# A change to a kernel

A Trainium2 kernel in Tile for eight cores. Each change is traced through the code before it is run; then its result is given, and at the end why.

## The inputs

From the reference program:

~~~python
D_MODEL = 2048
BATCH = 1
SEQ = 256
DEPTH = 1
HEAD_DIM = 64
SWA_HEADS = 16
SWA_KV_HEADS = 2
SWA_WINDOW = 128
DSA_HEADS = 8
DSA_KV_RANK = 128
IDX_HEADS = 8
IDX_DIM = 64
DSA_TOPK_MAX = 256
QBLOCK = 128
RET_HEADS = 8
RET_CHUNK = 128
A_WIDTH = SWA_HEADS * HEAD_DIM
B_WIDTH = DSA_HEADS * HEAD_DIM
C_WIDTH = RET_HEADS * HEAD_DIM
MIX_WIDTH = A_WIDTH + B_WIDTH + C_WIDTH
MIX_COLS = (
    A_WIDTH, SWA_KV_HEADS * HEAD_DIM, SWA_KV_HEADS * HEAD_DIM,
    B_WIDTH, DSA_KV_RANK, IDX_HEADS * IDX_DIM, IDX_DIM, IDX_HEADS,
    C_WIDTH, C_WIDTH, C_WIDTH, C_WIDTH,
)
MIX_IN_WIDTH = sum(MIX_COLS)
MIX_SPLITS = [int(v) for v in np.cumsum(MIX_COLS)[:-1]]
D_FF = 5504
N_MOD = 9
EPS = 1e-6
kernel_name = "hymba_style_swa_dsa_retention_macaron"
_drawn_inputs = setup_float32
def setup_float32(seed: int = 0) -> dict:
    key = jax.random.key(0)
    ks = jax.random.split(key, 17)
    f32 = jnp.float32
    nrm = lambda k, shp, sc: jax.random.normal(k, shp, f32) * sc
    return {
        "x": nrm(ks[0], (BATCH, SEQ, D_MODEL), 1.0),
        "c": nrm(ks[1], (BATCH, D_MODEL), 1.0),
        "ada_w": nrm(ks[2], (DEPTH, D_MODEL, N_MOD * D_MODEL), 0.5 * D_MODEL ** -0.5),
        "ada_b": nrm(ks[3], (DEPTH, N_MOD * D_MODEL), 0.01),
        "norm_g": 1.0 + nrm(ks[4], (DEPTH, 6, D_MODEL), 0.05),
        "ffn1_w_in": nrm(ks[5], (DEPTH, D_MODEL, 2 * D_FF), D_MODEL ** -0.5),
        "ffn1_w_out": nrm(ks[6], (DEPTH, D_FF, D_MODEL), D_FF ** -0.5),
        "ffn2_w_in": nrm(ks[7], (DEPTH, D_MODEL, 2 * D_FF), D_MODEL ** -0.5),
        "ffn2_w_out": nrm(ks[8], (DEPTH, D_FF, D_MODEL), D_FF ** -0.5),
        "mix_w_in": nrm(ks[9], (DEPTH, D_MODEL, MIX_IN_WIDTH), D_MODEL ** -0.5),
        "mix_w_out": nrm(ks[10], (DEPTH, MIX_WIDTH, D_MODEL), MIX_WIDTH ** -0.5),
        "swa_sinks": nrm(ks[11], (DEPTH, SWA_HEADS), 1.0),
        "dsa_kv_norm": 1.0 + nrm(ks[12], (DEPTH, DSA_KV_RANK), 0.05),
        "dsa_w_uk": nrm(ks[13], (DEPTH, DSA_KV_RANK, DSA_HEADS, HEAD_DIM), DSA_KV_RANK ** -0.5),
        "dsa_w_uv": nrm(ks[14], (DEPTH, DSA_KV_RANK, DSA_HEADS, HEAD_DIM), DSA_KV_RANK ** -0.5),
        "ret_norm": 1.0 + nrm(ks[15], (DEPTH, C_WIDTH), 0.05),
    }
def setup_float32(seed=0):
    import zlib
    import numpy as np
    out = dict(_drawn_inputs(seed))
    spreads = {}
    factors = {}
    for name, (base, spread) in spreads.items():
        noise = np.random.default_rng([zlib.crc32(name.encode()), seed]).standard_normal(out[name].shape)
        drawn = base * np.exp(spread * noise) if base else spread * noise
        out[name] = __import__('jax').numpy.asarray(drawn.astype(out[name].dtype))
    for name, factor in factors.items():
        out[name] = (out[name] * factor).astype(out[name].dtype)
    return out
def setup_inputs():
    return {k: jnp.asarray(v).astype(jnp.bfloat16) for k, v in setup_float32(0).items()}
~~~

## The kernel

This version passes the check below. Parts that the changes do not touch are left out, as marked.

~~~python
import math
import numpy as np
import concourse.bass as bass
from concourse import mybir
dt = mybir.dt
Alu = mybir.AluOpType
Act = mybir.ActivationFunctionType
AX = mybir.AxisListType
BF = dt.bfloat16
F32 = dt.float32
MESH = ("core_a", "core_b", "hbm")
NEG = -1.0e30
EPS = 1e-6
FF = 688
WN = 704 + 688
def input_shard_spec():
    return {
        "x": (None, MESH, None),
        "c": (None, MESH),
        "ada_w": (None, MESH, None),
        "ffn1_w_out": (None, MESH, None),
        "ffn2_w_out": (None, MESH, None),
        "swa_sinks": (None, MESH),
        "ret_norm": (None, MESH),
    }
def _consts():
# ... lines 27 to 41 left out
    tok = (p[:, None] // 8 == np.arange(16)[None, :]).astype(np.float32)
    return tab, sel.reshape(128, 16), rep, tok
def kernel(tc, ins, outs):
    nc = tc.nc
    SYNC = mybir.DependencyInfo(mybir.DependencyClass.Sync, mybir.DependencyReason.DATA)
    G8 = [list(range(8))]
    tabn, seln, repn, tokn = _consts()
    import ml_dtypes
# ... lines 50 to 56 left out
    with es:
        cst = es.enter_context(tc.sbuf_pool(name="cst", bufs=1))
        wp = es.enter_context(tc.sbuf_pool(name="wp", bufs=1))
        tp = es.enter_context(tc.sbuf_pool(name="tp", bufs=1))
        pp = es.enter_context(tc.psum_pool(name="pp", bufs=8))
        def ps(name, dtype=F32):
            return pp.tile([128, 512 if dtype == F32 else 1024], dtype, name=name, tag="ps")
        def C(shape, dtype, name):
            return cst.tile(shape, dtype, name=name)
        def T(shape, dtype, name, bufs=1, tag=None):
            return tp.tile(shape, dtype, name=name, tag=tag or name, bufs=bufs)
        E = mybir.EngineType
        es.enter_context(tc.manual_schedule(engines={E.PE, E.Activation, E.DVE, E.Pool, E.SP}))
        nc.scalar.preload_act_table_set("natural_log_exp_and_others")
        xo = C([32, 2048], BF, "xo")
        nc.sync.dma_start(out=xo[:], in_=ins["x"][0])
        crow = C([2, 128], BF, "crow")
        nc.scalar.dma_start(out=crow[:], in_=ins["c"][0].rearrange("(k p) -> k p", p=128))
        idn = C([128, 128], BF, "idn")
        nc.scalar.dma_start(out=idn[:], in_=idn_d[:, :])
# ... lines 77 to 82 left out
        rep = C([128, 128], F32, "rep")
        tokm = C([128, 16], F32, "tokm")
        wuk = C([128, 128], BF, "wuk")
        nc.gpsimd.memset(wuk[:], 0.0)
        wuv = C([128, 512], BF, "wuv")
        last = {}
        loads = []
        hold = []
        BUDGET = [3.8]
        def load(out, in_, run=512):
            n = 1
            for d in in_.shape:
                n *= d
            us = n * 2 / 330e3 * (1 if run >= 512 else 2)
            i = nc.sync.dma_start(out=out, in_=in_)
            tot, j = us, len(loads) - 1
            while j >= 0 and tot + loads[j][1] <= BUDGET[0]:
                tot += loads[j][1]
                j -= 1
            if j >= 0:
                tc.add_manual_dep(i.ins, loads[j][0].ins.name, SYNC, reason="pace")
            if hold:
                tc.add_manual_dep(i.ins, hold.pop().ins.name, SYNC, reason="leave the queue to an exchange")
            loads.append((i, us))
            return i
        ada_v = ins["ada_w"][0].rearrange("(k p) n -> p k n", p=128)
        wa = [None] * 9
        def load_ada(n):
            w = wp.tile([128, 2, 2048], BF, name="wa", tag="wa", bufs=3)
            for h in range(2):
                for k in range(2):
                    load(w[:, k, 1024 * h:1024 * h + 1024], ada_v[:, k, 2048 * n + 1024 * h:2048 * n + 1024 * h + 1024])
            wa[n] = w
        def load_win(name, qs=range(8)):
            v = ins[name][0].rearrange("(k p) n -> p k n", p=128)
            out = []
            for q in qs:
                w = wp.tile([128, 2848], BF, name="wi", tag="wi", bufs=8)
                wv = w[:, 0:2 * WN].rearrange("p (k n) -> p k n", k=2)
                load(wv[:, :, 0:704], v[:, 2 * q:2 * q + 2, bass.ds(pid * FF, 704)])
                load(wv[:, :, 704:WN], v[:, 2 * q:2 * q + 2, bass.ds(pid * FF + 5504, FF)])
                out += [wv[:, 0], wv[:, 1]]
            return out
        def load_wout(name, eng):
            v = ins[name][0]
            out = [wp.tile([128, 2048], BF, name="wo", tag="wo", bufs=6) for _ in range(6)]
            if eng:
                eng.memset(out[0][0:64, :], 0.0)
            for h in range(2):
                for k in range(6):
                    lo = 64 if k == 0 else 0
                    n = min(128, FF - (128 * k - 64))
                    c = slice(1024 * h, 1024 * h + 1024)
                    load(out[k][lo:n, c], v[128 * k - 64 + lo:128 * k - 64 + n, c])
            return out
        wa[0], wa[1] = [wp.tile([128, 2, 2048], BF, name="wa", tag="wa", bufs=3) for _ in range(2)]
        def load_ada_half(h, parts=(0, 1), ks=range(2)):
            for n in parts:
                for k in ks:
                    load(wa[n][:, k, 1024 * h:1024 * h + 1024],
                         ada_v[:, k, 2048 * n + 1024 * h:2048 * n + 1024 * h + 1024])
        load_ada_half(0)
        pid = nc.sync.partition_id()
        win1 = load_win("ffn1_w_in", [0])
        BUDGET[0] = 3.8
        nc.sync.dma_start(out=rows[0:96, :], in_=ins["norm_g"][0].rearrange("s (k p) -> (s k) p", p=128))
        nc.sync.dma_start(out=brow[:], in_=ins["ada_b"][0].rearrange("(h n p) -> n h p", h=2, p=128))
        nc.sync.dma_start(out=rows[98:99, :], in_=ins["dsa_kv_norm"][:, :])
        nc.sync.dma_start(out=rows[99:100, 0:64], in_=ins["ret_norm"][:, :])
        load(tab[:], tab_d[bass.ds(pid, 1)].rearrange("a p f -> p (a f)"))
        BUDGET[0] = 3.0
        win1 += load_win("ffn1_w_in", [1])
        BUDGET[0] = 3.8
        win1 += load_win("ffn1_w_in", [2])
        load_ada_half(1)
        BUDGET[0] = 3.8
        win1 += load_win("ffn1_w_in", range(3, 8))
        wout1 = load_wout("ffn1_w_out", nc.gpsimd)
        load_ada(2)
        agA = C([128, 8, 512], BF, "agA")
        agB = C([128, 8, 512], BF, "agB")
        a2d = C([128, 4, 8, 128], BF, "a2d")
        a2s = C([128, 4, 8, 128], BF, "a2s")
        qld = C([128, 8, 32], BF, "qld")
        iqd = C([64, 8, 32], BF, "iqd")
        md = [C([128, 8, n], F32, "md%d" % i) for i, n in enumerate((8, 16, 16, 16, 16, 16))]
        md0 = [C([128, 8, 16], F32, "md0%d" % h) for h in range(2)]
        mds = [C([128, 8, 16], F32, "mds%d" % h) for h in range(2)]
        cc = es.enter_context(tc.collective(
            replica_groups=G8, sems=42,
            shared_outs=[agA[:], agB[:], a2d[:], qld[:], iqd[:]] + [m[:] for m in md[1:6] + md0 + mds]))
        semi = iter(range(42))
        def allgather(dst, src):
            s = cc.sems[next(semi)]
            inc = cc.remote_dma_broadcast_einops(dst, src, remote_sem=s, repeat="R p f -> S p R f")
            cc.wait_inc(s, inc, acquire=[dst])
        def alltoall(dst, src):
            s = cc.sems[next(semi)]
            inc = cc.remote_dma_broadcast_einops(dst, src, remote_sem=s, rearrange="R p S f -> S p R f")
            cc.wait_inc(s, inc, acquire=[dst])
        ones = C([128, 128], BF, "ones")
        nc.vector.memset(ones[:], 1.0)
        wrm = C([128, 512], BF, "wrm")
        nc.vector.memset(wrm[:], 0.0)
        epsc = C([128, 1], F32, "epsc")
        nc.vector.memset(epsc[:], EPS)
        cond = C([128, 2], BF, "cond")
        pc = ps("pc", BF)
        nc.tensor.transpose(pc[:, 0:2], crow[:], idn[0:2, 0:2])
        cs_ = C([128, 2], F32, "cs_")
        nc.scalar.activation(cs_[:], pc[:, 0:2], Act.Exp, scale=-1.0)
        nc.vector.tensor_scalar(cs_[:], cs_[:], 1.0, None, Alu.add)
        nc.vector.reciprocal(cs_[:], cs_[:])
        nc.vector.tensor_tensor(cond[:], cs_[:], pc[:, 0:2], Alu.mult)
        xT = C([128, 2, 16, 16], F32, "xT")
        pt = ps("ptx", BF)
        for k in range(16):
            nc.tensor.transpose(pt[:, 32 * k:32 * k + 32], xo[:, 128 * k:128 * k + 128], idn[0:32, 0:32])
        nc.vector.tensor_copy(xT[:], pt[:, 0:512].rearrange("p (k h t) -> p h k t", k=16, h=2))
        def rstd_of(src_ps, n, scale, name):
            l = T([128, n], F32, name + "_l", tag="rs_l%d" % n, bufs=2)
            r = T([128, n], F32, name + "_r", tag="rs_r%d" % n, bufs=2)
            nc.scalar.activation(l[:], src_ps, Act.Ln, bias=epsc[:], scale=scale)
            nc.scalar.activation(r[:], l[:], Act.Exp, scale=-0.5)
            return r
        def square(src, name, n=16):
            sq = T([128, 16 * n], BF, "sq", tag="sq%d" % n, bufs=2)
            nc.scalar.activation(sq[:], src, Act.Square)
            return sq
        def token_rstd(sq, name, n=16):
            p_ = ps("pst")
            v = sq[:].rearrange("p (h k t) -> p h k t", k=16, t=16)
            for k in range(16):
                nc.tensor.matmul(p_[:, 0:n], ones[:], v[:, :, k, :], start=(k == 0), stop=(k == 15))
            return rstd_of(p_[:, 0:n], n, 1.0 / 2048, name)
        r1 = token_rstd(square(xT[:].rearrange("p h k t -> p (h k t)"), "x", 32), "r1", 32)
        n1 = T([128, 16, 32], BF, "hown", bufs=2)
        def norm0(f):
            nc.vector.tensor_tensor(
                n1[:, 8 * f:8 * f + 8].rearrange("p k (h t) -> p h k t", h=2), xT[:, :, 8 * f:8 * f + 8],
                r1[:].rearrange("p (h t) -> p h t", h=2).unsqueeze(2).to_broadcast([128, 2, 8, 16]), Alu.mult)
            allgather(agA[:, :, 256 * f:256 * f + 256], n1[:, 8 * f:8 * f + 8].rearrange("p a b -> p (a b)"))
        norm0(0)
        nc.scalar.preload_act_table(Act.Silu)
        def mod_group(i, parts, act=False):
            n = 16 * len(parts)
            p_ = ps("pmod")
            for j, part in enumerate(parts):
                for t in range(16):
                    for k in range(2):
                        nc.tensor.matmul(p_[:, 16 * j + t:16 * j + t + 1], wa[part][:, k, 128 * t:128 * t + 128],
                                         cond[:, k:k + 1], start=(k == 0), stop=(k == 1))
            mp = C([128, n], F32, "mp%d" % i)
            last["mp%d" % i] = (nc.scalar.copy if act else nc.vector.tensor_copy)(mp[:], p_[:, 0:n])
            allgather(md[i][:], mp[:])
        def mod_sum(i, parts):
            n = 16 * len(parts)
            m = C([128, n], F32, "mod%d" % i)
            nc.vector.tensor_reduce(m[:], md[i][:].rearrange("p r c -> p c r"), AX.X, Alu.add)
            nc.vector.tensor_tensor(m[:], m[:], adab[:, 16 * parts[0]:16 * parts[0] + n], Alu.add)
            return [m[:, 16 * j:16 * j + 16] for j in range(len(parts))]
        def warm(n):
            if n:
                w_ = ps("pwarm")
                for _ in range(n):
                    nc.tensor.matmul(w_[:, 0:512], idn[:], wrm[:], start=True, stop=True)
        def pre_vec(sc, i, name):
            v = C([128, 16], F32, name)
            nc.vector.scalar_tensor_tensor(v[:], sc, 1.0, gains[:, 16 * i:16 * i + 16], Alu.add, Alu.mult)
            return v[:]
        def post_vec(gt, i, w, name):
            v = C([128, 16], F32, name)
            nc.vector.scalar_tensor_tensor(v[:], gt, w, gains[:, 16 * i:16 * i + 16], Alu.mult, Alu.mult)
            return v[:]
        def mod_half(h, parts, dst):
            p_ = ps("pmod")
            for j, n in enumerate(parts):
                if j:
                    yield
                for t in range(8):
                    for k in range(2):
                        c = 1024 * h + 128 * t
                        nc.tensor.matmul(p_[:, 8 * j + t:8 * j + t + 1], wa[n][:, k, c:c + 128], cond[:, k:k + 1],
                                         start=(k == 0), stop=(k == 1))
            mp = C([128, 16], F32, "mph%d%d" % (parts[0], h))
            (nc.vector.tensor_copy if parts[0] == 0 else nc.scalar.copy)(mp[:], p_[:, 0:16])
            allgather(dst[h][:], mp[:])
        def half_vecs(h, src, lo, gi):
            m = C([128, 2, 8], F32, "modh%d%d" % (lo, h))
            nc.vector.tensor_reduce(m[:].rearrange("p j t -> p (j t)"), src[h][:].rearrange("p r c -> p c r"),
                                    AX.X, Alu.add)
            nc.vector.tensor_tensor(
                m[:], m[:], adab[:, 16 * lo:16 * lo + 32].rearrange("p (j t) -> p j t", j=2)[:, :, 8 * h:8 * h + 8],
                Alu.add)
            a1 = C([128, 8], F32, "Ah%d%d" % (lo, h))
            nc.vector.scalar_tensor_tensor(a1[:], m[:, 1], 1.0, gains[:, 16 * gi + 8 * h:16 * gi + 8 * h + 8],
                                           Alu.add, Alu.mult)
            return m, a1
        def mod0(h):
            for _ in mod_half(h, (0, 1), md0):
                pass
        def scale0(h):
            m, a1 = half_vecs(h, md0, 0, 0)
            for k in range(8):
                v = agA[:, :, 256 * h + 32 * k:256 * h + 32 * k + 32]
                nc.vector.tensor_scalar(v, v, a1[:, k:k + 1], m[:, 0, k:k + 1], Alu.mult, Alu.add)
        mod0(0)
        norm0(1)
        warm(3)
        pt = ps("ptr", BF)
        nc.tensor.transpose(pt[:, 0:128], rows[:], idn[:])
        nc.tensor.transpose(pt[:, 128:200], brow[:, 0, :], idn[0:72, 0:72])
        nc.tensor.transpose(pt[:, 256:328], brow[:, 1, :], idn[0:72, 0:72])
        gains = C([128, 128], F32, "gains")
        adab = C([128, 144], F32, "adab")
        nc.vector.tensor_copy(gains[:], pt[:, 0:128])
        nc.vector.tensor_copy(adab[:].rearrange("p (h n) -> p h n", h=2),
                              pt[:, 128:384].rearrange("p (h n) -> p h n", h=2)[:, :, 0:72])
        warm(6)
        for n in (3, 4):
            load_ada(n)
        load(wuk[:, 64:128], ins["dsa_w_uk"][0].rearrange("r h d -> r (h d)")[:, bass.ds(pid * 64, 64)])
        load(snk[:], ins["swa_sinks"][:, :])
        load(sel[:].rearrange("p a b -> p (a b)"), sel_d[:, :])
        load(rep[:], rep_d[:, :])
        scale0(0)
        hT1 = agA
        act0 = C([128, 6, 256], BF, "act")
        nc.gpsimd.memset(act0[0:64, 0, :], 0.0)
        Dst = T([128, 256], F32, "Dst", tag="s0")
# ... lines 313 to 316 left out
        nc.gpsimd.tensor_scalar(m2_[:], Dst[:], 128.0, NEG, Alu.is_ge, Alu.mult)
        nc.gpsimd.tensor_tensor(Mst[:], Mst[:], m2_[:], Alu.add)
        swab = T([128, 2, 384], F32, "swab")
        alib = T([128, 2, 256], F32, "alib", tag="Wsc")
        Dd = T([128, 256], F32, "Dd")
        nc.gpsimd.iota(Dd[:], [[-1, 256]], base=0, channel_multiplier=0, allow_small_or_imprecise_dtypes=True)
        nc.gpsimd.tensor_scalar(Dd[:], Dd[:], tab[:, 4:5], None, Alu.add)
        Cm = C([128, 256], F32, "Cm")
        nc.gpsimd.tensor_scalar(Cm[:], Dd[:], 0.0, NEG, Alu.is_lt, Alu.mult)
# ... lines 326 to 330 left out
        for u in range(2):
            nc.vector.scalar_tensor_tensor(swab[:, u, 0:128], Dst[:, 128:256], tab[:, u:u + 1], Mst[:, 128:256],
                                           Alu.mult, Alu.add)
            nc.vector.scalar_tensor_tensor(swab[:, u, 128:384], Dst[:], tab[:, u:u + 1], Mst[:], Alu.mult, Alu.add)
            nc.vector.scalar_tensor_tensor(alib[:, u], Dd[:], tab[:, 2 + u:3 + u], Cm[:], Alu.mult, Alu.add)
        swb = [C([128, 2, 384], BF, "swb%d" % i) for i in range(2)]
        alb = [C([128, 2, 256], BF, "alb%d" % i) for i in range(2)]
# ... lines 338 to 351 left out
        def hk1(k):
            return agA[:, :, 32 * k:32 * k + 32]
        def hk(ag):
            v = ag[:].rearrange("p r (h k t) -> p r h k t", h=2, k=16)
            return lambda k: v[:, :, :, k, :]
        def tok_half(t, h):
            return t.rearrange("p (s h t) -> p h s t", s=8, h=2)[:, h]
        def ffn(h_of, win, wout, tail, pre_out=None, early=None, ksplit=0, at=5):
            pg = [ps("pg%d" % i) for i in range(6)]
            def mm(k, i, half=None):
                m = min(128, WN - 128 * i)
                o = pg[i // 2][0:m, 256 * (i % 2):256 * (i % 2) + 256]
                r = h_of(k)
                if half is not None:
                    o, r = tok_half(o, half), r[:, :, half]
                nc.tensor.matmul(o, win[k][:, 128 * i:128 * i + m], r,
                                 start=(k == 0 and i % 2 == 0 and not half), stop=(k == 15), skip_group_check=True)
            if ksplit:
                for k, half, lo, hi in ((0, 0, 0, 11), (1, 0, 0, 5), (0, 1, 0, 11), (1, 0, 5, 11), (1, 1, 0, 11)):
                    for i in range(lo, hi):
                        mm(k, i, half)
            for k in range(ksplit, 12):
                if k == at and early:
                    early()
                for i in range(11):
                    mm(k, i)
            for lo, hi in ((0, 2), (2, 4), (4, 6), (6, 8), (8, 11)):
                for k in range(12, 16):
                    for i in range(lo, hi):
                        mm(k, i)
            sg = T([128, 6, 256], BF, "sg")
            act = act0
            def fl(t):
                return t.rearrange("p a b -> p (a b)")
            for b in range(3):
                nc.scalar.activation(fl(sg[64:128, 2 * b:2 * b + 2]), pg[b][0:64, :], Act.Silu)
                n = 512 if b < 2 else 256
                nc.scalar.activation(fl(sg[0:64, 2 * b + 1:2 * b + 1 + n // 256]), pg[b][64:128, 0:n], Act.Silu)
            nc.scalar.preload_act_table_set("natural_log_exp_and_others")
            nc.vector.tensor_tensor(act[64:128, 0, :], sg[64:128, 0, :], pg[2][64:128, 256:512], Alu.mult)
            nc.vector.tensor_tensor(fl(act[:, 1:3]), fl(sg[:, 1:3]), pg[3][:], Alu.mult)
            nc.vector.tensor_tensor(fl(act[:, 3:5]), fl(sg[:, 3:5]), pg[4][:], Alu.mult)
            nc.vector.tensor_tensor(act[0:112, 5, :], sg[0:112, 5, :], pg[5][0:112, 0:256], Alu.mult)
            mi = [128, 128, 128, 128, 128, 112]
            if pre_out:
                pre_out()
            def part(ch, b, js, po):
                for k in range(6):
                    m = mi[k]
                    for j in js:
                        jt = 8 * (ch % 2) + 4 * b + j
                        nc.tensor.matmul(po[:, 128 * j:128 * j + 128], wout[k][0:m, 128 * jt:128 * jt + 128],
                                         tok_half(act[0:m, k, :], ch // 2), start=(j == 0 and k == 0), stop=(k == 5),
                                         skip_group_check=True)
            pipeline(part, tail)
        def evict_out(ch, b, po, act):
            o = a2s[:, ch].rearrange("p s (j t) -> p j s t", t=16)[:, 4 * b:4 * b + 4]
            i_ = po[:].rearrange("p (j s t) -> p j s t", j=4, s=8)
            last["evict"] = (nc.scalar.copy if act else nc.vector.tensor_copy)(o, i_)
        def send(ch, fs=slice(0, 128)):
            alltoall(a2d[:, ch, :, fs], a2s[:, ch, :, fs])
        def chunk(part, ch, mid=None, evict=(0, 1), halves=range(2)):
            for b in halves:
                po = ps("po")
                if b == 1 and mid:
                    part(ch, b, range(2), po)
                    mid()
                    part(ch, b, range(2, 4), po)
                else:
                    part(ch, b, range(4), po)
                evict_out(ch, b, po, evict[b])
                if ch == 3:
                    send(ch, slice(64 * b, 64 * b + 64))
            if b and ch < 3:
                send(ch)
        def sum8(ch, py, first=True):
            for fs in (slice(0, 64), slice(64, 128)) if ch == 3 else (slice(0, 128),):
                for r in range(8):
                    nc.tensor.matmul(py[:, fs], idn[:], a2d[:, ch, r, fs], start=(first and r == 0), stop=(r == 7),
                                     skip_group_check=True)
        def pipeline(part, tail):
            chunk(part, 0)
            chunk(part, 1)
            tail.early()
            chunk(part, 2)
            py = [ps("py%d" % h) for h in range(2)]
            def sums(ch):
                sum8(ch, py[ch // 2][:, 128 * (ch % 2):128 * (ch % 2) + 128], ch % 2 == 0)
            sums(0)
            a, b = [tail.chain(h, py[h][:, 0:256]) for h in range(2)]
            def mid():
                sums(1)
                next(a)
            chunk(part, 3, mid)
            next(a)
            if not tail.rows:
                tail.late(0)
                sums(2)
                next(a)
                tail.late(1)
            next(a, None)
            if tail.rows:
                sums(2)
            sums(3)
            next(b)
            next(b)
            if not tail.rows:
                next(b)
                tail.idle(0)
            next(b, None)
            tail.idle(1)
        def bc16k(v):
            return v.unsqueeze(2).to_broadcast([128, 16, 16])
        def bc16t(r):
            return r[:].unsqueeze(1).to_broadcast([128, 16, 16])
        def flat(t):
            return t.rearrange("p a b -> p (a b)")
        def block_chain(get, hown, ag, name, raw=False):
            def chain(h, py):
                sq = square(py, name)
                if raw:
                    yield
                u = T([128, 16, 16], F32, "u", bufs=2)
                nc.vector.tensor_tensor(u[:], py.rearrange("p (k t) -> p k t", k=16), bc16k(get("G")), Alu.mult)
                yield
                ry = token_rstd(sq, "ry")
                yield
                nc.vector.tensor_tensor(u[:], u[:], bc16t(ry), Alu.mult)
                if raw:
                    yield
                xs = xT[:, h]
                nc.vector.tensor_tensor(xs, xs, u[:], Alu.add)
                sq = square(flat(xs), name)
                yield
                if raw:
                    rx = token_rstd(sq, "rx")
                    yield
                    last[name] = nc.vector.tensor_tensor(hown[:, h], xs, bc16t(rx), Alu.mult)
                else:
                    u = T([128, 16, 16], F32, "u", bufs=2)
                    nc.vector.tensor_tensor(u[:], xs, bc16k(get("A")), Alu.mult)
                    rx = token_rstd(sq, "rx")
                    nc.vector.tensor_tensor(u[:], u[:], bc16t(rx), Alu.mult)
                    nc.vector.tensor_tensor(hown[:, h], u[:], bc16k(get("S")), Alu.add)
                allgather(ag[:, :, 256 * h:256 * h + 256], flat(hown[:, h]))
            return chain
        class Tail:
            def __init__(self, chain, early=lambda: None, late=lambda i: None, idle=lambda i: None, rows=False):
                self.chain, self.early, self.late, self.idle, self.rows = chain, early, late, idle, rows
        def second_half():
            mod0(1)
            scale0(1)
        vec = {}
        def vec1():
            gt1, = mod_sum(1, [2])
            vec["G"] = post_vec(gt1, 1, 0.5, "G1")
        def late1(i):
            if i == 0:
                mod_group(4, [4], True)
                mod_group(5, [3], True)
            else:
                sc2, = mod_sum(4, [4])
                vec["A"] = pre_vec(sc2, 2, "A2")
                vec["S"], = mod_sum(5, [3])
        psw, pda_ = [], []
        def bias2(i):
            if i == 0:
                for u in range(2):
                    psw.append(ps("psw%d" % u))
                    for j in range(2):
                        nc.tensor.matmul(psw[u][:, 0:384], idn[:], swb[j][:, u], start=(j == 0), stop=False,
                                         skip_group_check=True)
                pda_.append(ps("pda"))
                for j in range(2):
                    nc.tensor.matmul(pda_[0][:], idn[:], alb[j][:].rearrange("p a b -> p (a b)"), start=(j == 0),
                                     stop=False, skip_group_check=True)
            else:
                warm(1)
        def early1():
            mod_group(1, [2])
            vec1()
        h2 = T([128, 2, 16, 16], BF, "hown", bufs=2)
        ffn(hk1, win1, wout1, Tail(block_chain(vec.get, h2, agB, "b1"), early1, late1, bias2), early=second_half)
        mv = ins["mix_w_in"][0].rearrange("(k p) n -> p k n", p=128)
        wI, wz, waq, wkv, wbq, wqk, wcg = [
            wp.tile([128, 2848], BF, name="wi", tag="wi", bufs=8)[:, 0:16 * n].rearrange("p (k n) -> p k n", k=16)
            for n in (136, 128, 128, 128, 64, 128, 128)]
        def strip(w, lo, n, col):
            st = 4 if n == 128 else 8
            for k in range(0, 16, st):
                load(w[:, k:k + st, lo:lo + n], mv[:, k:k + st, bass.ds(col, n)], run=2 * n)
        BUDGET[0] = 2.8
        strip(wI, 0, 64, pid * 64 + 1920)
        hold.append(last["mp4"])
        strip(wI, 64, 72, 2432)
        strip(waq, 0, 128, pid * 128)
# ... lines 548 to 557 left out
        strip(wz, 0, 128, 1792)
        load(tokm[:], tok_d[:, :])
        mo = ins["mix_w_out"][0]
        wom = [wp.tile([128, 2048], BF, name="wo", tag="wo", bufs=6) for _ in range(6)]
        nc.gpsimd.memset(wom[1][64:128, :], 0.0)
        for h in range(2):
            cs = slice(1024 * h, 1024 * h + 1024)
            load(wom[0][:, cs], mo[bass.ds(pid * 128, 128), cs])
            load(wom[1][0:64, cs], mo[bass.ds(pid * 64 + 1536, 64), cs])
        load_ada(5)
        load(wuv[:], ins["dsa_w_uv"][0].rearrange("r h d -> r (h d)"))
        BUDGET[0] = 3.4
        for g in range(4):
            for h in range(2):
                cs = slice(1024 * h, 1024 * h + 1024)
                load(wom[2 + g][:, cs], mo[1024 + 128 * g:1152 + 128 * g, cs])
        BUDGET[0] = 3.0
        wa[6], wa[7] = [wp.tile([128, 2, 2048], BF, name="wa", tag="wa", bufs=3) for _ in range(2)]
        load_ada_half(0, (6, 7))
        load_ada_half(1, (6,))
        w2t = wp.tile([128, 2848], BF, name="wi", tag="wi", bufs=8)
        win2 = [w2t[:, WN * k:WN * k + WN] for k in range(2)]
        def load_w2(k, b):
            lo, n = ((0, 704), (704, FF))[b]
            load(win2[k][:, lo:lo + n],
                 ins["ffn2_w_in"][0][128 * k:128 * k + 128, bass.ds(pid * FF + (5504 if b else 0), n)])
        load_w2(0, 0)
        load_w2(0, 1)
# ... lines 586 to 588 left out
        wukT = C([128, 128], BF, "wukT")
        pt = ps("ptk", BF)
        nc.tensor.transpose(pt[:, 0:128], wuk[:], idn[:])
        nc.scalar.copy(wukT[:], pt[:, 0:128])
        nc.scalar.activation(Rt[:], Rt[:], Act.Exp, scale=tab[:, 5:6])
        nc.gpsimd.tensor_tensor(Rt[:], Rt[:], E0[:], Alu.mult)
        sink4 = C([128, 2, 2], F32, "sink4")
        p_ = ps("psk")
        nc.tensor.matmul(p_[:, 0:2], ones[0:1, :], snk[0:1, :], start=True, stop=True)
        nc.vector.tensor_copy(sink4[:], p_[:, 0:2].unsqueeze(2).to_broadcast([128, 2, 2]))
        h_of = hk(agB)
        def proj(p_, w, ks=range(16), half=None, m=128):
            for k in ks:
                o, r = p_[0:m, 0:256], h_of(k)
                if half is not None:
                    o, r = tok_half(o, half), r[:, :, half]
                nc.tensor.matmul(o, w[:, k, 0:m], r, start=(k == 0 and not half), stop=(k == 15),
                                 skip_group_check=True)
        pI, paq = ps("pI"), ps("paq")
        proj(pI, wI, half=0)
        p_ = ps("piw")
# ... lines 610 to 614 left out
        p_ = ps("piw2")
# ... lines 616 to 636 left out
        W = T([128, 2, 256], F32, "Wsc")
# ... lines 638 to 657 left out
        pt = ps("pta", BF)
# ... lines 659 to 665 left out
        def topk(n):
            for _ in range(n):
                cur, oth = state
                m8 = T([128, 8], F32, "m8", bufs=2)
                nc.vector.max(m8[:], cur[:, 0:256])
                nc.vector.match_replace(oth[:], m8[:], cur[:, 0:256], -3.0e38)
                state[:] = [oth, s1 if cur is psc else cur]
# ... lines 673 to 721 left out
        def swa_t(u):
            v = ptp[:, 512 * u:512 * u + 384]
            for j in range(3):
                nc.tensor.transpose(v[:, 128 * j:128 * j + 128], pr[:, u, 128 * j:128 * j + 128], idn[:])
            nc.scalar.copy(prT[u][:].rearrange("p a b -> p (a b)"), v)
        def swa_o(u):
            o = poa[64 * u:64 * u + 64]
            nc.tensor.matmul(o[:, 0:128], tva[:, 0], prT[u][:, 0, :], start=True, stop=True,
                             skip_group_check=True)
            nc.tensor.matmul(o[:, 128:256], tva[:, 0], prT[u][:, 1, :], start=True, stop=False,
                             skip_group_check=True)
            nc.tensor.matmul(o[:, 128:256], tva[:, 1], prT[u][:, 2, :], start=False, stop=True,
                             skip_group_check=True)
# ... lines 735 to 811 left out
        pt = ps("pto", BF)
        for b in range(2):
            nc.tensor.transpose(pt[0:64, 128 * b:128 * b + 128], on[:, b], idn[:])
        nc.scalar.mul(ocT[0:64, :], pt[0:64, 0:256], gains[0:64, 99:100])
        def part2(ch, b, js, po):
            for j in js:
                jt = 8 * (ch % 2) + 4 * b + j
                o = po[:, 128 * j:128 * j + 128]
                nc.tensor.matmul(o, wom[0][:, 128 * jt:128 * jt + 128], tok_half(oaT[:], ch // 2),
                                 start=(j == 0), stop=False, skip_group_check=True)
                nc.tensor.matmul(o, wom[1][:, 128 * jt:128 * jt + 128], tok_half(ocT[:], ch // 2),
                                 start=False, stop=True, skip_group_check=True)
        for u in range(2):
            nc.tensor.matmul(pda[:, 256 * u:256 * u + 256], qld[:, 4 * u:4 * u + 4, :].rearrange("p g t -> p (g t)"),
                             cT[:], start=False, stop=True, skip_group_check=True)
        dp = T([128, 2, 256], BF, "dp")
        dm = [T([128, 1], F32, "dm%d" % u) for u in range(2)]
# ... lines 829 to 831 left out
        for u in range(2):
            nc.scalar.activation(dp[:, u], pda[:, 256 * u:256 * u + 256], Act.Exp, bias=dm[u][:], accum_out=de[u][:])
        po = ps("po")
        part2(0, 0, range(4), po)
        evict_out(0, 0, po, 0)
        for u in range(2):
            nc.vector.reciprocal(de[u][:], de[u][:])
            nc.vector.tensor_scalar(dp[:, u], dp[:, u], de[u][:], None, Alu.mult)
        chunk(part2, 0, halves=(1,))
        po = ps("po")
        part2(1, 0, range(4), po)
        cn = T([128, 2, 128], BF, "cn")
        pt = ps("ptc", BF)
        for b in range(2):
            nc.tensor.transpose(pt[:, 128 * b:128 * b + 128], cT[:, 128 * b:128 * b + 128], idn[:])
        nc.scalar.copy(cn[:].rearrange("p b r -> p (b r)"), pt[:, 0:256])
        dpT = [T([128, 256], BF, "dpT%d" % b) for b in range(2)]
        for b in range(2):
            pt = ps("ptd", BF)
            for u in range(2):
                nc.tensor.transpose(pt[:, 128 * u:128 * u + 128], dp[:, u, 128 * b:128 * b + 128], idn[:])
            if b == 0:
                nc.vector.tensor_copy(dpT[b][:], pt[:, 0:256])
            else:
                nc.scalar.copy(dpT[b][:], pt[:, 0:256])
        evict_out(1, 0, po, 0)
        chunk(part2, 1, halves=(1,))
        p_ = ps("pol")
        for b in range(2):
            nc.tensor.matmul(p_[:, 0:256], cn[:, b, :], dpT[b][:], start=(b == 0), stop=(b == 1))
        olT = T([128, 256], BF, "olT")
        nc.vector.tensor_scalar(olT[:], p_[:, 0:256], kvg, None, Alu.mult)
        chunk(part2, 2, halves=(0,))
        p_ = ps("pob")
        for u in range(2):
            for g in range(4):
                h = 2 * g + u
                nc.tensor.matmul(p_[64 * u:64 * u + 64, 32 * g:32 * g + 32], wuv[:, 64 * h:64 * h + 64],
                                 olT[:, 32 * h:32 * h + 32], start=True, stop=True,
                                 skip_group_check=True)
        obT = T([128, 4, 32], BF, "obT")
        nc.vector.tensor_copy(obT[:].rearrange("p a b -> p (a b)"), p_[:, 0:128])
        chunk(part2, 2, halves=(1,))
        chunk(part2, 3)
        y2 = ps("y2")
        y2v = y2[:].rearrange("p (h k t) -> p h k t", h=2, k=16)
        for g in range(4):
            for kt in range(16):
                nc.tensor.matmul(y2v[:, :, kt, :], wom[2 + g][:, 128 * kt:128 * kt + 128], obT[:, g, :],
                                 start=(kt == 0 and g == 0), stop=False, skip_group_check=True)
        sum8(0, y2[:, 0:128], False)
        sum8(1, y2[:, 128:256], False)
        (gt2,) = mod_sum(2, [5])
        vec2 = {"G": post_vec(gt2, 3, 1.0, "G2")}
        h3 = T([128, 2, 16, 16], BF, "hown", bufs=2)
        chain2 = block_chain(vec2.get, h3, agA, "b2", raw=True)
        a, b = [chain2(h, y2[:, 256 * h:256 * h + 256]) for h in range(2)]
        next(a)
        next(a)
        next(a)
        sum8(2, y2[:, 256:384], False)
        sum8(3, y2[:, 384:512], False)
        next(b)
        next(a)
# ... lines 896 to 907 left out
        x32 = T([128, 2, 2, 16, 8], F32, "x32")
        xrow = C([128, 2, 256], F32, "xrow")
        def order(h):
            nc.vector.tensor_copy(x32[:, h], xT[:, h].rearrange("p (a b) t -> p b t a", b=2))
# ... lines 912 to 914 left out
        def apply3(h):
            m, a3 = vecs[h] if h in vecs else half_vecs(h, mds, 6, 4)
            for k in range(8):
                if h == 0 and k < 2:
                    for t in range(2):
                        todo[t].append((agA[:, :, 256 * t + 16 * k:256 * t + 16 * k + 16], a3, m, k))
                else:
                    todo[2].append((hk(agA)(8 * h + k), a3, m, k))
            if h:
                flush((2,))
        def flush(ts):
            for q in [todo[t] for t in ts]:
                for v, a_, m_, k in q:
                    nc.vector.tensor_scalar(v, v, a_[:, k:k + 1], m_[:, 0, k:k + 1], Alu.mult, Alu.add)
                q.clear()
        todo = [[], [], []]
        next(b)
        next(b, None)
        apply3(0)
        flush((0,))
        prow = ps("prow")
        for h in range(2):
            for c in range(2):
                nc.tensor.transpose(prow[:, 256 * h + 128 * c:256 * h + 128 * c + 128],
                                    x32[:, h, c].rearrange("p t a -> p (t a)"), idf[:])
        next(mod1, None)
        warm(1)
        BUDGET[0] = 3.4
        hold.append(last["b2"])
        load_w2(1, 1)
        BUDGET[0] = 3.8
        win2 += load_win("ffn2_w_in", range(1, 8))
        wout2 = load_wout("ffn2_w_out", None)
        load_ada(8)
        nc.scalar.preload_act_table(Act.Silu)
        flush(range(3))
        apply3(1)
        nc.scalar.copy(xrow[:].rearrange("p h f -> p (h f)"), prow[:])
        nc.vector.memset(wout2[0][0:64, :], 0.0)
        vec3 = {}
        def early3():
            mod_group(3, [8])
            (gt3,) = mod_sum(3, [8])
            vec3["G"] = post_vec(gt3, 5, 0.5, "G3")
        orow = T([128, 2, 256], BF, "orow")
        ov = outs[0][0].rearrange("(r h t) (a f) -> h (t a) r f", r=8, h=2, a=8)
        def chain3(h, py):
            sq = square(py, "b3")
            u = T([128, 2, 16, 8], BF, "u16", bufs=2)
            nc.vector.tensor_tensor(u[:], py.rearrange("p (a b t) -> p b t a", b=2, t=16),
                                    vec3["G"].rearrange("p (a b) -> p b a", b=2).unsqueeze(2)
                                    .to_broadcast([128, 2, 16, 8]), Alu.mult)
            yield
            p_ = ps("pst")
            for k in range(16):
                nc.tensor.matmul(p_[:, 0:16], ones[:], sq[:, 16 * k:16 * k + 16], start=(k == 0), stop=(k == 15))
            own = T([128, 16], F32, "own", bufs=2)
            ms = T([128, 1], F32, "ms", bufs=2)
            nc.vector.scalar_tensor_tensor(own[:], p_[:, 0:16], 1.0, tokm[:], Alu.mult, Alu.mult, accum_out=ms[:])
            pt = ps("ptf", BF)
            for b in range(2):
                nc.tensor.transpose(pt[:, 128 * b:128 * b + 128], u[:, b].rearrange("p t a -> p (t a)"), idn[:])
            ry = rstd_of(ms[:], 1, 1.0 / 2048, "ryt")
            for q in range(2):
                qs = slice(64 * q, 64 * q + 64)
                nc.vector.scalar_tensor_tensor(orow[qs, h], pt[qs, 0:256], ry[qs, 0:1], xrow[qs, h], Alu.mult, Alu.add)
                allgather(agB[qs, :, 256 * h:256 * h + 256], orow[qs, h])
            yield
        ffn(hk(agA), win2, wout2, Tail(chain3, early3, rows=True), ksplit=2)
        for h in range(2):
            for q in range(2):
                qs = slice(64 * q, 64 * q + 64)
                (nc.sync if h * q == 0 else nc.scalar).dma_start(out=ov[h][qs], in_=agB[qs, :, 256 * h:256 * h + 256])
~~~

## The check

Each version is built for the chip and then run in the instruction-level simulator with its race detector on. The run must end, and the outputs must be finite and agree with the reference within bounds. A version can fail by a data race, a semaphore race, a deadlock, NaN or inf, wrong values, a read of memory that it has not written, or a refusal by the build. The simulator fills memory that was never written with NaN and refuses most reads of bytes that still belong to an earlier tile. Tile gives a tile its slot at its first write; tiles of one tag take their slots in the order in which the code first writes them, while other ready work may be reordered; a deadlock over slots is found when the kernel is built. The race detector takes semaphore waits and drains, with what follows from them, as order. Queue order serves between TensorE's matmuls and transposes, except in the row-tile case below; on another engine it does not order a compute instruction's write after an earlier compute instruction's read, whatever the distance. It also counts as data races, when nothing orders them, two engines on one PSUM bank and 32-partition quadrant, reads included; two matmuls from different row tiles of one tiling mode into one bank and quadrant; and two Pool instructions in which different Q7 cores both read or both write the same 16 partitions, the cores being counted from each operand's start partition. A wait on an engine's compute instruction covers its earlier compute instructions. Most reads of SBUF or PSUM bytes last written under another tensor's name are refused, padding included.

## Change 1, to the kernel above

~~~diff
--- before.py
+++ after.py
@@ -967,21 +967,22 @@
             yield
             p_ = ps("pst")
             for k in range(16):
-                nc.tensor.matmul(p_[:, 0:16], ones[:], sq[:, 16 * k:16 * k + 16], start=(k == 0), stop=(k == 15))
-            own = T([128, 16], F32, "own", bufs=2)
-            ms = T([128, 1], F32, "ms", bufs=2)
-            nc.vector.scalar_tensor_tensor(own[:], p_[:, 0:16], 1.0, tokm[:], Alu.mult, Alu.mult, accum_out=ms[:])
+                nc.tensor.matmul(p_[:, 0:1], sq[:, 16 * k:16 * k + 16].unsqueeze(2).to_broadcast([128, 16, 8]),
+                                 ones[:, 0:1], start=(k == 0), stop=(k == 15))
             pt = ps("ptf", BF)
             for b in range(2):
                 nc.tensor.transpose(pt[:, 128 * b:128 * b + 128], u[:, b].rearrange("p t a -> p (t a)"), idn[:])
-            ry = rstd_of(ms[:], 1, 1.0 / 2048, "ryt")
+            ry = rstd_of(p_[:, 0:1], 1, 1.0 / 2048, "ryt")
             for q in range(2):
                 qs = slice(64 * q, 64 * q + 64)
-                nc.vector.scalar_tensor_tensor(orow[qs, h], pt[qs, 0:256], ry[qs, 0:1], xrow[qs, h], Alu.mult, Alu.add)
+                last["row"] = nc.vector.scalar_tensor_tensor(orow[qs, h], pt[qs, 0:256], ry[qs, 0:1], xrow[qs, h], Alu.mult, Alu.add)
                 allgather(agB[qs, :, 256 * h:256 * h + 256], orow[qs, h])
             yield
         ffn(hk(agA), win2, wout2, Tail(chain3, early3, rows=True), ksplit=2)
         for h in range(2):
             for q in range(2):
                 qs = slice(64 * q, 64 * q + 64)
-                (nc.sync if h * q == 0 else nc.scalar).dma_start(out=ov[h][qs], in_=agB[qs, :, 256 * h:256 * h + 256])
+                st = (nc.sync if h * q == 0 else nc.scalar).dma_start(
+                    out=ov[h][qs], in_=agB[qs, :, 256 * h:256 * h + 256])
+                if (h, q) == (0, 1):
+                    tc.add_manual_dep(st.ins, last["row"].ins.name, SYNC, reason="leave the queue to an exchange")
~~~

### Trace

1. The hunks in order.
   - In `chain3`, the 16 matmuls into `p_ = ps("pst")` swap roles. The stationary operand was `ones[:]` and becomes `sq[:, 16k:16k+16]` broadcast to [128,16,8]. The moving operand becomes `ones[:, 0:1]`, and the output shrinks from `p_[:, 0:16]` to `p_[:, 0:1]`.
   - `own`, `ms` and the VectorE `scalar_tensor_tensor` with `accum_out` are removed, and with them the only printed read of `tokm`.
   - `rstd_of` now takes `p_[:, 0:1]` (PSUM) in place of `ms[:]` (SBUF).
   - The row `scalar_tensor_tensor` is recorded in `last["row"]`.
   - The final stores are held in `st`, and the store for (h,q) = (0,1) gains a manual Sync dependency on `last["row"]`.

2. Values of the new matmul. It computes `lhsT.T @ rhs`. The stationary free index is m = 8·t + a, with t in 0..15 and a in 0..7, and its column holds `sq[:, 16k + t]`. The result for partition m is the sum over p of `sq[p, 16k + m//8]`, accumulated over k = 0..15.
   - At k=0, partitions 0..7 get token 0 of columns 0..15.
   - At k=7 the columns are 112..127.
   - At k=15 they are 240..255, and partitions 120..127 get token 15.

   The old code put all 16 token sums on every partition and kept column p//8 through `tokm`. The printed line of `_consts` is `tok = (p[:, None] // 8 == np.arange(16)[None, :])`. Its sum along the free axis is exactly the token p//8, so the same number arrives.

3. Does that partition layout match the consumer? The transposed operand is `u[:, b].rearrange("p t a -> p (t a)")` with u of shape [128,2,16,8], so the partition of `pt` is 8·t + a. `ry[qs, 0:1]` at partition 8t+a therefore holds the rstd of token t. The column order of `sq` also has to be k-major: `square(py)` is flat over 256, and py is read as "(a b t)" with t=16 innermost, so column 16k+t is token t of block k. The layouts agree.

4. Legality of the operands. `sq` is bf16 in SBUF, with 16·8 = 128 stationary columns over 128 partitions. `ones[:, 0:1]` is bf16, one moving column, the same width as `cond[:, k:k + 1]` in `mod_group`. Could the zero step of the stationary operand be refused? The pattern takes its partitions from dim 0, one row per step, and the later dims are element steps 1 and 0 inside the row, which the Trainium skill's SBUF page states to be the form of an operand. Its tensor engine page gives fast weight load a column step range of -1,023 to 1,024, which contains 0. The skill does not say how a two-dimensional stationary pattern is split into the four chunks; each chunk of 32 columns is 4 tokens by 8 copies, a regular piece. No printed line forbids the three-dimensional shape, although every earlier printed stationary operand is two-dimensional; a small doubt stays on the builder.

5. Accumulation bits. k=0 has `start=True`. With 128 output partitions this clears the bits of the bank in all four quadrants and overwrites column 0. k=1..15 find column 0's bits set and add; k=15 stops. Does another group open in the same bank between them? `pt = ps("ptf", BF)` is another live tile of tag "ps", hence another of the 8 banks, and its transposes are issued after k=15. The group stays intact. The contraction covers all 128 rows, so no row tiles arise.

6. Who reads `p_` now? Formerly VectorE read it, and ScalarE read `ms`. Now ScalarE alone reads it, in `nc.scalar.activation(l[:], src_ps, Act.Ln, bias=epsc[:], scale=scale)`. Nothing else touches the bank: PE has finished by the dependency on k=15, and the slot's next tile waits for that Ln. `token_rstd` already hands `p_[:, 0:n]` to the same function, so PSUM as the input type is established, and ScalarE may read PSUM. Only column 0 is read, and k=0..15 wrote it on all 128 partitions, so no unwritten byte enters. The sum of squares is positive, and `EPS` is added before the logarithm.

7. The removed VectorE instruction took its waits with it. It waited for the PE matmuls, and ScalarE waited for it through `ms`. Now Ln waits for PE directly, Exp writes `r`, and the row operation on VectorE reads `pt` (PE), `ry` (ACT), and `xrow` (ACT copy, written before `ffn`). Tile tracks each of these by operand, so no order rested on the removed line. `tokm` is still loaded by `load(tokm[:], tok_d[:, :])`; being unread harms nothing, and the pacing list `loads` keeps its entry.

8. Slots: does the earlier or later release of a bank make a cycle? In `chain3`, `pst` is first written, then `ptf`, as before. `pst` is freed by the Ln, which needs only the 16 matmuls and `epsc`. No later PE instruction is needed for it, so no bank waits on a successor. The tags `own` and `ms` disappear, which only shrinks the pool. `rs_l1` and `rs_r1` keep two buffers for h=0 and h=1.

9. The manual dependency. The calls run `pipeline`, where `next(b)`, `next(b)`, `next(b, None)` take chain h=1 through both yields before `ffn` returns. `last["row"]` is therefore set, and is the h=1, q=1 row operation. Its type has `.ins`, as `last["b2"]` from `tensor_tensor` does; a DMA's `.ins` is used in `load`. Argument order is also that of `load`: the waiting instruction first, the awaited name second.

10. Can that wait deadlock? The store order is (0,0) sync, (0,1) sync, (1,0) sync, (1,1) scalar. The SP queue stops at (0,1) until VectorE finishes row h=1, q=1. That operation needs `pt`, `ry` and `xrow`, which descend from `a2d` exchanges issued earlier in program order. All four `allgather` calls of `chain3` also stand before the stores. No input of the row operation follows (0,1) on SP. Other cores need this core's broadcasts, not its stores to `ov`, so no cycle crosses cores. The store of (1,0) must wait for the exchange of that same half anyway.

11. Do the stores still read `agB` after arrival? Each allgather ends with `cc.wait_inc(s, inc, acquire=[dst])` on its own semaphore, and the count of semaphores drawn is unchanged, still within 42. The added edge only delays one read, and nothing rewrites `agB` afterwards.

12. Weighing. The sums, partition order, bits, banks and waits all hold. The riskiest new access is the zero-step stationary read of `sq`; it is in bounds, bf16, stays within its partition rows, and is validated by `tok`'s definition. The remaining uncertainty is a builder objection to its shape, for which no printed line gives cause. The forecast is that the run ends with matching values.

Verdict before the run: it passes the check (chance of passing: 84 in 100).

### Result

The version was refused by the build.

~~~text
AssertionError: matmul: the stationary operand (lhsT) lowers to [[256, 128], [1, 16], [0, 8]], which must be a [K, M] pattern with exactly one free dimension (got 3 dims including the partition dim); slice or rearrange lhsT so its free dims merge (the compiler back end: "RHS AP can only have one free dimension")
~~~

## Trying a fix

The build refuses the stationary operand of the new sum in `chain3`. Its pattern [[256, 128], [1, 16], [0, 8]] is `sq`: 128 partitions of 256 elements, 16 tokens at step 1, then 8 copies at step 0 from `.unsqueeze(2).to_broadcast([128, 16, 8])`. Steps 1 and 0 cannot merge, whereas lhsT may have only one free dimension. The changed `nc.tensor.matmul` line sets this off. A repair that keeps `sq` stationary here needs 128 real columns per block, ordered 8*t + a. A broadcast copy of `sq` into a [128, 256, 8] tile supplies them: `16 * k:16 * k + 16` is then a run of 128 elements. VectorE takes a broadcast input elsewhere, as for `sink4`, so the repeat belongs there. The other printed stationary operands are slices or merged views with one free dimension.

~~~diff
--- before.py
+++ after.py
@@ -961,4 +961,6 @@
         def chain3(h, py):
             sq = square(py, "b3")
+            sq8 = T([128, 256, 8], BF, "sq8", tag="x32")
+            nc.vector.tensor_copy(sq8[:], sq[:].unsqueeze(2).to_broadcast([128, 256, 8]))
             u = T([128, 2, 16, 8], BF, "u16", bufs=2)
             nc.vector.tensor_tensor(u[:], py.rearrange("p (a b t) -> p b t a", b=2, t=16),
@@ -968,5 +970,5 @@
             p_ = ps("pst")
             for k in range(16):
-                nc.tensor.matmul(p_[:, 0:1], sq[:, 16 * k:16 * k + 16].unsqueeze(2).to_broadcast([128, 16, 8]),
+                nc.tensor.matmul(p_[:, 0:1], sq8[:, 16 * k:16 * k + 16, :].rearrange("p t a -> p (t a)"),
                                  ones[:, 0:1], start=(k == 0), stop=(k == 15))
             pt = ps("ptf", BF)
~~~

Each stationary slice becomes one free dimension of 128 adjacent elements holding the intended values. `sq8` takes 4096 bytes per partition, twice the size of `x32`, whose last reads are the `prow` transposes before `ffn`, so 2048 bytes per partition are added. With one slot, the copy of h=1 waits for the 16 matmuls of h=0, which precede it in `pipeline`; no cycle arises. The manual dependency and the unread `tokm`, hidden by the refusal, remain the smaller risks. Chance of passing: 87 in 100.

The patched version passed the check.

The pass confirms the cure: each stationary slice of `sq8` is one run of 128, with the zero step moved to a VectorE input. Each half has as many VectorE operations as before the change: the one that wrote `own` and `ms` after the sums is gone, and the copy into `sq8`, 2048 elements per partition, now stands before them. Through the single `x32` slot, h=1's copy waits for h=0's matmuls. The manual dependency and the unread `tokm` passed alongside, not tested alone. The claim about other stationary operands rests, for `tva[:, 0]` and `on[:, b]`, on left-out declarations. The patched version was not run on a chip.

## Why change 1 failed

Two neighbouring free dimensions that each have a count above 1 merge only if the outer step equals the inner step times the inner count. Here that product is 0·8 = 0, while the outer step is 1. The one-free-dimension rule comes from the build's message. Before the change `ones[:]` was stationary, and the slice of `sq` was moving, each with one free dimension.

On a chip. The build refuses this version, so no program exists and nothing reaches a chip.

The trace in hindsight. Step 4 went wrong. It noted the zero step and closed with "No printed line forbids the three-dimensional shape, although every earlier printed stationary operand is two-dimensional". The SBUF page's statement on partitions and element steps covers operands in general; the step took it as permission for lhsT. The fast-weight-load range speaks of a single step between columns, and this pattern has two, 1 and 0.

The printed code gave a hint, not the rule. Even `qld[:, 4 * u:4 * u + 4, :].rearrange("p g t -> p (g t)")` is merged to one run of 128 before it is stationary, while multi-dimensional patterns such as `hk1(k)` appear as moving operands.

The arithmetic of steps 2 and 3 holds, and the patched version relies on it: `sq8` keeps the order 8·t + a. Step 12 named this operand riskiest, yet said that no printed line gave cause for the doubt. It also called the read "validated by `tok`'s definition"; that definition bears on the values that arrive, not on whether the builder takes the operand.

To carry over. When a change makes a sliced or broadcast view the stationary operand of a matmul, write out its step and count pairs and check that all free dimensions merge into one; a zero-step inner broadcast of a multi-column slice does not.
